# A change to a kernel

A Trainium2 kernel in raw Bass. Each change is traced through the code before it is run; then its result is given, and at the end why.

## The inputs

From the reference program:

~~~python
D_MODEL = 1024
BATCH = 1
SEQ = 512
DEPTH = 2
CHUNK = 64
NORM_EPS = 1e-6
L2_EPS = 1e-6
D_FF = 2816
MACARON_WEIGHT = 0.5
DN_HEADS = 4
DN_HEAD_DIM = 128
DN_WIDTH = DN_HEADS * DN_HEAD_DIM
CONV_K = 4
SWA_Q_HEADS = 8
SWA_KV_HEADS = 2
SWA_GROUP = SWA_Q_HEADS // SWA_KV_HEADS
SWA_HEAD_DIM = 64
SWA_Q_WIDTH = SWA_Q_HEADS * SWA_HEAD_DIM
SWA_KV_WIDTH = SWA_KV_HEADS * SWA_HEAD_DIM
SWA_WINDOW = 128
WINDOW_CHUNKS = SWA_WINDOW // CHUNK
ROPE_THETA = 10000.0
MIX_SPLIT_SIZES = (DN_WIDTH, DN_WIDTH, DN_WIDTH, DN_WIDTH, DN_HEADS, DN_HEADS,
                   SWA_Q_WIDTH, SWA_KV_WIDTH, SWA_KV_WIDTH, D_MODEL, D_MODEL)
MIX_IN_WIDTH = sum(MIX_SPLIT_SIZES)
kernel_name = "hybrid_gdn_swa_macaron_block"
_drawn_inputs = setup_inputs
def setup_inputs(seed: int = 0) -> dict:
    key = jax.random.key(seed)
    ks = jax.random.split(key, 24)
    f32 = jnp.float32
    def dense(k, fan_in, fan_out):
        return jax.random.normal(k, (DEPTH, fan_in, fan_out), f32) * fan_in ** -0.5
    def gain(k, n):
        return 1.0 + 0.02 * jax.random.normal(k, (DEPTH, n), f32)
    dt = jnp.exp(jax.random.uniform(ks[10], (DEPTH, DN_HEADS), f32, math.log(1e-3), math.log(1e-1)))
    return {
        "x": jax.random.normal(ks[0], (BATCH, SEQ, D_MODEL), f32),
        "ffn1_pre_norm": gain(ks[1], D_MODEL),
        "ffn1_w_in": dense(ks[2], D_MODEL, 2 * D_FF),
        "ffn1_w_out": dense(ks[3], D_FF, D_MODEL),
        "ffn1_post_norm": gain(ks[4], D_MODEL),
        "mix_pre_norm": gain(ks[5], D_MODEL),
        "mix_w_in": dense(ks[6], D_MODEL, MIX_IN_WIDTH),
        "dn_conv_w": jax.random.normal(ks[7], (DEPTH, CONV_K, 3 * DN_WIDTH), f32) * CONV_K ** -0.5,
        "dn_a_log": jnp.log(jax.random.uniform(ks[8], (DEPTH, DN_HEADS), f32, 1.0, 16.0)),
        "dn_dt_bias": dt + jnp.log(-jnp.expm1(-dt)),
        "dn_out_norm": gain(ks[9], DN_HEAD_DIM),
        "swa_sinks": jax.random.normal(ks[11], (DEPTH, SWA_Q_HEADS), f32),
        "w_branch_a": dense(ks[12], DN_WIDTH, D_MODEL),
        "w_branch_b": dense(ks[13], SWA_Q_WIDTH, D_MODEL),
        "mix_w_out": dense(ks[14], D_MODEL, D_MODEL),
        "mix_post_norm": gain(ks[15], D_MODEL),
        "ffn2_pre_norm": gain(ks[16], D_MODEL),
        "ffn2_w_in": dense(ks[17], D_MODEL, 2 * D_FF),
        "ffn2_w_out": dense(ks[18], D_FF, D_MODEL),
        "ffn2_post_norm": gain(ks[19], D_MODEL),
    }
def setup_inputs(seed=0):
    import zlib
    import numpy as np
    out = dict(_drawn_inputs(seed))
    spreads = {}
    factors = {'ffn1_post_norm': 2.955,
     'dn_out_norm': 8.839,
     'swa_sinks': 8.0,
     'ffn2_pre_norm': 4.145,
     'ffn2_post_norm': 16.281,
     'mix_post_norm': 3.0}
    for name, (base, spread) in spreads.items():
        noise = np.random.default_rng([zlib.crc32(name.encode()), seed]).standard_normal(out[name].shape)
        drawn = base * np.exp(spread * noise) if base else spread * noise
        out[name] = jnp.asarray(drawn.astype(out[name].dtype))
    for name, factor in factors.items():
        out[name] = (out[name] * factor).astype(out[name].dtype)
    return out
~~~

## The kernel

This version passes the check below. Parts that the changes do not touch are left out, as marked.

~~~python
import concourse.bass as bass
from concourse import mybir
from contextlib import ExitStack
DEPTH, SEQ, D, FF = 2, 512, 1024, 2816
P = 128
KT = D // P
FT = FF // P
TT = SEQ // P
CH = 64
NCH = SEQ // CH
H = 4
EPS = 1e-6
DK_SCALE = float(P) ** -0.5
SWA_SCALE = float(CH) ** -0.5
RING = 4
RAWS = 2
A_CHUNKS = KT // 2
# ... lines 18 to 28 left out
LAYER_TILES = 2 * FFN_TILES + M_TILES
# ... lines 30 to 32 left out
GROUPS = FT // 2
FIRST, FINAL = 1, GROUPS - 1
UNITS = 7
FAST = FINAL * UNITS
# ... lines 37 to 43 stand in the diff
def ends(L, n):
    return L == DEPTH - 1 and n == 2
def m_unit(j):
    return UNIT_M + (4 * j if j < 16 else 64 + 2 * (j - 16) if j < 20 else 72 + 4 * (j - 20) if j < 48 else 184 + (j - 48))
# ... lines 48 to 151 left out
    seen, use = {b: 0 for b in (2, 3, 4, 5, 6, 7)}, {}
# ... lines 153 to 169 left out
    def at(self, layer, n):
        return layer * self.per + (n + self.grant)
def trunk(nc, wstream, swstream, xin, xtin, par, gpost, consts, rope, out):
# ... lines 173 to 175 left out
    with ctx:
# ... lines 177 to 179 left out
        def at(name, shape, off, dt=f32):
            return nc.alloc_sbuf_tensor_at(name, shape, dt, offset=base + int(off))
        X_AT, HHI_AT, HLO_AT = 0, 16 * kb, 60 * kb
# ... lines 183 to 185 left out
        uhi = at("uhi", [P, KT, SEQ], 104 * kb, f32r)
        ulo = at("ulo", [P, KT, SEQ], 120 * kb, f32r)
# ... lines 188 to 190 left out
        tmp = at("tmp", [P, 6, SEQ], 184 * kb)
# ... lines 192 to 204 left out
        rb = small("rb", SEQ)
# ... lines 206 to 221 left out
        S = at("S", [P, H, P], 48 * kb)
# ... lines 223 to 244 left out
        hf = at("hf", [P, FT, SEQ], HLO_AT)
        uf = at("uf", [P, KT, SEQ], 76 * kb)
# ... lines 247 to 271 left out
        ps = ctx.enter_context(nc.psum_tensor("ps", [P, 8 * SEQ], f32))
        def bank(b, lo=0, n=SEQ, p0=0, p1=P):
            return ps[p0:p1, b * SEQ + lo:b * SEQ + lo + n]
# ... lines 275 to 277 left out
        def sem(name, per, grant=0):
            return Signal(ctx.enter_context(nc.semaphore(name)), per, grant)
# ... lines 280 to 283 left out
        tile_read = sem("tile_read", LAYER_TILES, 8)
# ... lines 285 to 287 left out
        xt_in = [sem(f"xt_in{i}", 0) for i in range(KT)]
        half_in, half_hi, half_lo = sem("half_in", 0), sem("half_hi", 0), sem("half_lo", 0)
        diag_done, rb_made, rb_out = sem("diag_done", 0), sem("rb_made", 0), sem("rb_out", 0)
        silu_scaled, h_scaled = sem("silu_scaled", 0), sem("h_scaled", 0)
# ... lines 292 to 304 left out
        u_hi = sem("u_hi", 48, 16)
        u_lo = sem("u_lo", 48, 16)
        m_read = sem("m_read", 38)
        ff_tanh = sem("ff_tanh", 4)
        h_hi = sem("h_hi", 2 * FT)
        h_lo = sem("h_lo", 2 * FT)
        w_in = [[sem(f"w_in{i}_{a}", 16 * FINAL) for a in range(2)] for i in range(4)]
# ... lines 312 to 318 stand in the diff
        gate1, gate2, y22_done, y21_done, h1_done, h2_done = \
            (sem(n, 2 * FINAL) for n in ("gate1", "gate2", "y22_done", "y21_done", "h1_done", "h2_done"))
        gs1_done, gs2_done, hs_done = sem("gs1_done", 0), sem("gs2_done", 0), sem("hs_done", 0)
# ... lines 322 to 417 left out
        def pc(layer, col, n=1):
# ... lines 419 to 423 left out
        def turned_at(h, k, lo=0, n=2 * P):
            return bank(4 * h + 2 * (k // 4) + k % 2, (k % 4) // 2 * 2 * P + lo, n)
        def stage_gain(st, L, k):
            return pc(L, G_PRE[st] + k)
        block = ctx.enter_context(nc.Block())
        @block.sync
        def _(sp):
            def load_xt(k):
                sp.dma_start(xT[:, k, :], xtin[k]).then_inc(xt_in[k].h, 16)
            sp.dma_start(prm[:, 0:KT], par[:, 0:KT]).then_inc(g0_in.h, 16)
# ... lines 434 to 440 left out
            sp.dma_start(prm[:, KT:], par[:, KT:]).then_inc(par_in.h, 16)
            sp.dma_start(con[:, 0:P], consts[:, 0:P]).then_inc(id_in.h, 16)
            for k in range(6, KT):
# ... lines 444 to 456 left out
            def ffn(L, f):
                c, unit = CHUNK_A[f], UNIT_A[f]
                load(L, c, c)
                for g in range(FIRST, GROUPS):
# ... lines 461 to 464 left out
                    else:
                        sp.wait_ge(*of_unit(unit_done, L, f, unit_no(g, Q_A) - LO_SLOTS))
                    load_part(L, f, g, W_11, whole(f, g, Q_A))
                    if g == 1:
                        if (L, f) == (0, 0):
                            sp.wait_ge(u_lo.h, u_lo.at(0, 0))
# ... lines 471 to 474 left out
                        sp.wait_ge(*of_group(sum3, L, f, g - 1))
                    load_part(L, f, g, W_12, r12[:, :, :])
                    if g == 1:
# ... lines 478 to 484 stand in the diff
                    load_part(L, f, g, W_22, r22[g % 2])
                    if g == 1:
                        sp.wait_ge(gemm_done.h, gemm_done.at(L, unit + 8))
                    else:
                        sp.wait_ge(*of_unit(unit_done, L, f, unit_no(g, Q_A2) - LO_SLOTS))
                    load_part(L, f, g, W_21, whole(f, g, Q_A2))
# ... lines 491 to 498 left out
            for L in range(DEPTH):
                ffn(L, 0)
                for j in range(M_CHUNKS):
                    load(L, CHUNK_M + j, CHUNK_M + j, 512 if j + 3 in HALVES else 1024)
                    if j == 12:
# ... lines 504 to 507 left out
                        for a in range(2):
                            h = slice(CH * a, CH * a + CH)
# ... lines 510 to 527 left out
        def _(pe):
# ... lines 529 to 543 left out
            def first_group(L, st, c):
                for h in range(2):
                    u0, cols = 16 * (st - 1) + 8 * h, slice(2 * P * h, 2 * P * h + 2 * P)
                    for s in range(4):
                        if h == 0:
                            pe.wait_ge(split_done.h, split_done.at(L, c + s + 1))
                        for pair in ((0, 1), (2, 3)) if s == 0 else (range(4),):
                            for i in range(2):
                                k = 2 * s + i
                                pe.wait_ge(u_lo.h, u_lo.at(L, u0 + k + 1))
                                for m in pair:
                                    if h == 0 and k == 0:
                                        pe.wait_ge(u_lo.h, u_lo.at(L, u0 + (3, 4, 7, 8)[m]))
# ... lines 557 to 564 left out
            def head_group():
                for s in range(4):
                    for i in range(2):
# ... lines 568 to 575 left out
                        pe.wait_ge(u_lo.h, u_lo.at(0, 2 * (k + 1) - 16))
# ... lines 577 to 590 left out
            def out_stage(L, n, c, kn, shi, slo, before):
                def part(k, t):
# ... lines 593 to 616 left out
                part(end[0], 3).then_inc(gemm_done.h, 1)
                for k in end[1:]:
                    last = part(k, 2)
# ... lines 620 to 622 left out
                for k in end[1:]:
                    last = part(k, 3)
# ... lines 625 to 627 left out
            def chunk(L, c, s, outs, ks, bhi, blo, k0, kn, before=None):
                pe.wait_ge(split_done.h, split_done.at(L, c + 1))
                for m, o in enumerate(outs):
                    if before is not None:
                        before(m)
                    for i, k in enumerate(ks):
                        last = mm3(o, s, i * len(outs) + m, bhi[:, k, :], blo[:, k, :], k == k0, k == kn - 1)
                    last.then_inc(gemm_done.h, 1)
            def tokens_of(u, k):
                if u in (Q_D, Q_B, Q_C, Q_C2):
                    i = {Q_D: S_3, Q_B: S_2, Q_C: S_1, Q_C2: S_4}[u]
                    return chi[i][:, k, :], clo[i][:, k, :]
                row = {Q_A: 0, Q_A2: 4, Q_D2: 4}[u] + k
                cols = slice(2 * P, 4 * P) if u == Q_D2 else slice(0, 2 * P)
                return uhi[:, row, cols], ulo[:, row, cols]
            def product(f, g, u):
                hi, lo = operand(f, g, u)
                b = role(g, {Q_A: 0, Q_D: 3, Q_B: 1, Q_A2: 0, Q_C: 2, Q_D2: 3, Q_C2: 2}[u])
                for i in range(2):
                    o = bank(b, 2 * P * i, 2 * P)
                    for k in range(4):
                        lh, ll = hi[:, k, i * P:(i + 1) * P], lo[:, k, i * P:(i + 1) * P]
                        bhi, blo = tokens_of(u, k)
                        pe.matmul(o, lh, bhi, start=u in (Q_A, Q_D) and i == 0 and k == 0, stop=False, skip_group_check=True)
                        pe.matmul(o, lh, blo, start=False, stop=False, skip_group_check=True)
                        last = pe.matmul(o, ll, bhi, start=False, stop=True, skip_group_check=True)
                return last
            def fast_group(L, f, g):
                def combined(i):
# ... lines 657 to 662 stand in the diff
                if g == 2:
                    pe.wait_ge(tile_read.h, tile_read.at(L, TILE_A[f] + 4))
                elif g > 2:
                    pe.wait_ge(*of_group(gate1, L, f, g - 2))
                product(f, g, Q_A).then_inc(unit_done.h, 1)
                pe.wait_ge(*of_unit(unit_lo, L, f, unit_no(g, Q_D)))
                combined(S_3)
                if g > 2:
                    pe.wait_ge(*of_group(y21_done, L, f, g - 2))
                product(f, g, Q_D).then_inc(unit_done.h, 1)
                pe.wait_ge(*of_unit(unit_lo, L, f, unit_no(g, Q_B)))
                combined(S_2)
                pe.wait_ge(*of_move(SEED_B, L, f, g))
                product(f, g, Q_B).then_inc(unit_done.h, 1)
                pe.wait_ge(*of_unit(unit_lo, L, f, unit_no(g, Q_A2)))
                product(f, g, Q_A2).then_inc(unit_done.h, 1)
                pe.wait_ge(*of_unit(unit_lo, L, f, unit_no(g, Q_C)))
                combined(S_1)
                pe.wait_ge(*of_move(SEED_C, L, f, g))
                product(f, g, Q_C).then_inc(unit_done.h, 1)
                pe.wait_ge(*of_unit(unit_lo, L, f, unit_no(g, Q_D2)))
                pe.wait_ge(*of_move(KEPT_D, L, f, g))
                product(f, g, Q_D2).then_inc(unit_done.h, 1)
                pe.wait_ge(*of_unit(unit_lo, L, f, unit_no(g, Q_C2)))
                combined(S_4)
                pe.wait_ge(*of_group(y22_done, L, f, g))
                product(f, g, Q_C2).then_inc(unit_done.h, 1)
# ... lines 690 to 709 left out
            def mixer(L):
# ... lines 711 to 914 left out
                for j in range(3, 48):
# ... lines 916 to 927 left out
                    elif j >= 40:
                        grp, i = (j - 40) // 2, j % 2
                        y = (ybhi, yblo) if grp < 2 else (yahi, yalo)
                        def before(m, grp=grp, i=i):
                            if i == 0 and grp == 0:
                                pe.wait_ge(m_read.h, m_read.at(L, 34 + m + 1))
                            elif i == 0:
                                pe.wait_ge(tile_read.h, tile_read.at(L, TILE_M + 4 * grp + m - 4 + 1))
# ... lines 936 to 940 left out
                def before_out(k, b):
# ... lines 942 to 945 left out
                    else:
                        pe.wait_ge(tile_read.h, tile_read.at(L, TILE_M + 12 + b + 1))
# ... lines 948 to 954 left out
        def _(act):
            def split(s, slot_free, cols=1024):
                act.wait_ge(raw_ready[s].h, slot_free[0])
                act.wait_ge(gemm_done.h, slot_free[1])
                act.activation(whi[:, s, 0:cols], raw[:, s % RAWS, 0:cols], ACT.Copy).then_inc(hi_done.h, 1)
# ... lines 960 to 990 left out
            def u_round(L, st, h):
                for k in range(KT):
                    act.wait_ge(turned.h, turned.at(L, 8 * (st - 1) + 4 * h + 3 + k // 4))
                    if k >= 2:
                        act.wait_ge(u_lo.h, u_lo.at(L, 16 * (st - 1) + 8 * h + k - 1))
                    act.activation(uhi[:, k, 2 * P * h:2 * P * h + 2 * P], turned_at(h, k), ACT.Copy, scale=stage_gain(st, L, k)) \
# ... lines 997 to 1023 left out
            def unit_round(L, f, g, u):
                n = unit_no(g, u)
                if u in (Q_A, Q_A2, Q_C2):
                    i = {Q_A: W_11, Q_A2: W_21, Q_C2: W_22}[u]
                    act.wait_ge(*of_part(i, L, f, g))
                else:
                    act.wait_ge(*of_group({Q_D: sum3, Q_B: sum22, Q_C: sum11, Q_D2: sum4}[u], L, f, g))
                if n >= HI_SLOTS:
                    act.wait_ge(*of_unit(unit_done, L, f, n - HI_SLOTS))
                elif n == 0 and (L, f) == (0, 0):
# ... lines 1034 to 1045 stand in the diff
                act.wait_ge(*of_unit(unit_done, L, f, unit_no(g, Q_A)))
                if g == 2:
                    free_of_first(L, f)
# ... lines 1049 to 1057 stand in the diff
                act.wait_ge(*of_unit(unit_done, L, f, unit_no(g, Q_B)))
                if g > 2:
                    act.wait_ge(*of_group(h1_done, L, f, g - 2))
                act.activation(bank(role(g, 2)), bank(role(g, 1)), ACT.Copy).then_inc(moved.h, 1)
                act.activation(tmp[:, 0, :], bank(role(g, 1)), ACT.Copy).then_inc(moved.h, 1)
# ... lines 1063 to 1068 stand in the diff
                else:
                    act.wait_ge(*of_unit(unit_done, L, f, unit_no(g, Q_A2)))
                    act.activation(tmp[:, 4, :], bank(role(g, 0)), ACT.Tanh, scale=0.5).then_inc(tanh_done.h, 1)
            def second_tanh(L, f, g):
                if (L, f) == (0, 0):
                    act.wait_ge(gs2_done.h, g)
                else:
                    act.wait_ge(*of_group(y21_done, L, f, g))
                if g > 1:
                    act.wait_ge(*of_group(h2_done, L, f, g - 1))
                act.activation(tmp[:, 5, :], tmp[:, 0, :], ACT.Tanh, scale=0.5).then_inc(tanh_done.h, 1)
            def first_out(L, f):
# ... lines 1081 to 1087 stand in the diff
            def h_round(L, f, k):
                free = {0: Q_D, 1: Q_B, 2: Q_C, 3: Q_C2}.get(k // 4, Q_C2)
                act.wait_ge(*of_unit(unit_done, L, f, unit_no(FINAL, free)))
                if k < 2:
                    act.wait_ge(tile_read.h, tile_read.at(L, TILE_A[f] + 4))
                else:
                    act.wait_ge(*of_group(h2_done, L, f, k // 2))
                act.activation(hhi[:, k, :], hf[:, k, :], ACT.Copy, scale=0.5).then_inc(h_hi.h, 1)
            def ffn(L, f):
                ub, last = UNIT_A[f] + 4 * A_CHUNKS, CHUNK_A[f] + A_CHUNKS
                def out_split(i):
                    c = last + i
                    if i < 4:
# ... lines 1101 to 1121 stand in the diff
                    unit_round(L, f, g, Q_D2)
                    unit_round(L, f, g, Q_C2)
                    keep_b(L, f, g)
# ... lines 1125 to 1127 left out
                    first_tanh(L, f, g)
                    if g < FINAL:
                        unit_round(L, f, g + 1, Q_A)
                        unit_round(L, f, g + 1, Q_D)
                    else:
                        out_split(0)
                        out_split(1)
                        second_tanh(L, f, g)
                        out_split(2)
                        h_round(L, f, 2)
                for i in range(3, B_CHUNKS):
                    out_split(i)
                    h_round(L, f, i)
                    if i == 13 and f == 0:
                        act.activation(bab[:, :].rearrange("p (k c) -> p k c", c=16)[:, :, 0:8], pc(L, C_BA, 64).rearrange("p (k c) -> p k c", c=8),
                                       ACT.Copy).then_inc(ba_hi.h, 1)
                boundary(L, 2 * f, CHUNK_A[f] + A_CHUNKS + B_CHUNKS, ub + B_CHUNKS - LAST)
            def mixer(L):
                def ready(step, b):
                    act.wait_ge(misc[b].h, misc[b].at(L, USE[step, b] + 1))
                def do(step):
                    k = step[0]
                    if k == "evac" and step[1] < 38:
# ... lines 1151 to 1155 left out
                        if i >= 22:
                            act.activation(gates[:, i - 22, :], bank(b), ACT.Tanh, scale=0.5).then_inc(m_read.h, 1)
                        else:
# ... lines 1159 to 1166 left out
                            act.activation(dst, chunks(bank(b)) if 12 <= i < 16 else bank(b), ACT.Copy).then_inc(m_read.h, 1)
                    elif k == "conv":
# ... lines 1169 to 1173 left out
                        act.activation(tmp[:, 4 + i % 2, :], cv[:, h, 0:SEQ], ACT.Copy, scale=pc(L, C_CONV + 4 * i)).then_inc(tap0.h, 1)
                    elif k == "silu":
                        i = step[1]
                        act.wait_ge(conv_done.h, conv_done.at(L, i + 1))
                        act.activation(tmp[:, i % 2, :], tmp[:, 4 + i % 2, :], ACT.Tanh, scale=0.5).then_inc(c_tanh.h, 1)
# ... lines 1179 to 1234 left out
                    elif k == "invp":
# ... lines 1236 to 1238 left out
                        act.activation(block_cols(Pm[:, 8 * i:8 * i + 8, :], lev, 0), half_cols(bank(b, 0, 256), lev),
                                       ACT.Copy).then_inc(misc_out[b].h, 1)
                    elif k == "zcp":
# ... lines 1242 to 1246 left out
                        act.activation(Zf[CH:P, :, CH:P], Z[CH:P, :, :], ACT.Copy).then_inc(zf_copied.h, 1)
# ... lines 1248 to 1284 left out
                    elif k == "sc":
# ... lines 1286 to 1291 left out
                        for b4 in range(4):
                            last = act.activation(pexp[n % 2][:, b4, 0:w], bank(5, b4 * P, w), ACT.Exp, bias=mneg[:, b4:b4 + 1],
                                                  scale=SWA_SCALE, accum_out=sm[:, b4:b4 + 1])
# ... lines 1295 to 1308 left out
                    elif k == "so":
                        t = step[1]
                        if t:
                            ready(step, 7)
                            for h in range(H):
                                last = act.activation(tmp[:, 2, h * P:(h + 1) * P], bank(7, h * P, P), ACT.Copy,
                                                      scale=exs[:, 4 * t + h:4 * t + h + 1])
# ... lines 1316 to 1394 left out
        def _(dve):
            dve.sem_inc(split_done.h, 4)
            dve.sem_inc(tile_read.h, 8)
# ... lines 1398 to 1408 left out
            def y_mean(L, n, t):
                w = 1.0 if n == 1 else 4.0
                dve.wait_ge(ysq_done.h, ysq_done.at(L, 4 * n + t + 1))
                dve.tensor_scalar(msy[:, t:t + 1], ssy[:, t:t + 1], w / D, w * EPS, ALU.mult, ALU.add).then_inc(msy_done.h, 1)
# ... lines 1413 to 1423 left out
            def x_add(L, n, t):
# ... lines 1425 to 1427 left out
                for half in range(2):
                    dve.wait_ge(yg_done.h, yg_done.at(L, 8 * n + 2 * t + half + 1))
                    xt = x[:, t, half * SEQ:(half + 1) * SEQ]
                    dve.scalar_tensor_tensor(xt, slot_of(t, half), ry[:, t:t + 1], xt, ALU.mult, ALU.add).then_inc(x_new.h, 1)
            def x_mean(L, st, t):
                dve.wait_ge(xsq_done.h, xsq_done.at(L, 4 * (st - 1) + t + 1))
                dve.tensor_scalar(msx[:, t:t + 1], ssx[:, t:t + 1], 1.0 / D, EPS, ALU.mult, ALU.add).then_inc(msx_done.h, 1)
            def u_rest(L, st, h):
                for k in range(KT):
                    c = slice(2 * P * h, 2 * P * h + 2 * P)
                    dve.wait_ge(u_hi.h, u_hi.at(L, 16 * (st - 1) + 8 * h + k + 1))
                    dve.scalar_tensor_tensor(ulo[:, k, c], turned_at(h, k), stage_gain(st, L, k), uhi[:, k, c].bitcast(f32), ALU.mult,
                                             ALU.subtract).then_inc(u_lo.h, 1)
# ... lines 1441 to 1470 left out
            def sum_3(L, f, g):
                dve.wait_ge(*of_part(W_12, L, f, g))
                dve.wait_ge(*of_part(W_22, L, f, g))
                if g > 1:
                    dve.wait_ge(*of_unit(unit_done, L, f, unit_no(g, Q_D) - LO_SLOTS))
                dve.tensor_tensor(whole(f, g, Q_D), r12[:, :, :], r22[g % 2], ALU.add).then_inc(sum3.h, 1)
            def sum_11(L, f, g):
                dve.wait_ge(*of_part(W_11, L, f, g))
                dve.wait_ge(*of_part(W_12, L, f, g))
                if g > 1:
                    dve.wait_ge(*of_unit(unit_done, L, f, unit_no(g, Q_C) - LO_SLOTS))
                dve.tensor_tensor(whole(f, g, Q_C), r12[:, :, :], whole(f, g, Q_A), ALU.add).then_inc(sum11.h, 1)
            def sum_22(L, f, g):
                dve.wait_ge(*of_group(sum11, L, f, g))
                dve.wait_ge(*of_part(W_22, L, f, g))
                if g > 1:
                    dve.wait_ge(*of_unit(unit_done, L, f, unit_no(g, Q_B) - LO_SLOTS))
                else:
                    dve.wait_ge(gemm_done.h, gemm_done.at(L, UNIT_A[f] + 4))
                dve.tensor_tensor(whole(f, g, Q_B), whole(f, g, Q_C), r22[g % 2], ALU.add).then_inc(sum22.h, 1)
            def sum_4(L, f, g):
                dve.wait_ge(*of_group(sum22, L, f, g))
                dve.wait_ge(*of_part(W_21, L, f, g))
                if g > 1:
                    dve.wait_ge(*of_unit(unit_done, L, f, unit_no(g, Q_D2) - LO_SLOTS))
                else:
                    dve.wait_ge(gemm_done.h, gemm_done.at(L, UNIT_A[f] + 16))
                dve.tensor_tensor(whole(f, g, Q_D2), whole(f, g, Q_B), whole(f, g, Q_A2), ALU.add).then_inc(sum4.h, 1)
            def unit_rest(L, f, g, u):
                hi, lo = operand(f, g, u)
                dve.wait_ge(*of_unit(unit_hi, L, f, unit_no(g, u)))
                if u == Q_C2:
                    if g == 1:
                        dve.wait_ge(gemm_done.h, gemm_done.at(L, UNIT_A[f] + 4))
                    else:
                        dve.wait_ge(*of_unit(unit_done, L, f, unit_no(g, u) - LO_SLOTS))
                dve.tensor_tensor(lo, whole(f, g, u), hi.bitcast(f32), ALU.subtract).then_inc(unit_lo.h, 1)
# ... lines 1508 to 1524 stand in the diff
                dve.wait_ge(c_hi.h, c_hi.at(L, 4 * f + i + 1))
                dve.tensor_tensor(clo[i][:, :, :], cf[i][:, :, :], chi[i][:, :, :].bitcast(f32), ALU.subtract).then_inc(c_lo.h, 1)
            def y22(L, f, g):
                dve.wait_ge(*of_unit(unit_done, L, f, unit_no(g, Q_C)))
                dve.wait_ge(*of_move(KEPT_D, L, f, g))
                dve.tensor_tensor(tmp[:, 1, :], bank(role(g, 2)), tmp[:, 1, :], ALU.subtract).then_inc(y22_done.h, 1)
            def y21(L, f, g):
                dve.wait_ge(*of_unit(unit_done, L, f, unit_no(g, Q_D2)))
                dve.wait_ge(*of_move(KEPT_R, L, f, g))
                dve.tensor_tensor(tmp[:, 0, :], bank(role(g, 3)), tmp[:, 0, :], ALU.subtract).then_inc(y21_done.h, 1)
                if (L, f) == (0, 0):
                    dve.wait_ge(*of_group(y21_done, L, f, g))
                    dve.tensor_tensor(wide(tmp[:, 0, :]), wide(tmp[:, 0, :]), rb_half(1), ALU.mult).then_inc(gs2_done.h, 1)
            def rb_half(i):
                return rb[:, 256 * i:256 * i + 256].rearrange("p (a c) -> p a c", a=1).to_broadcast([P, 2, 256])
            def scaled_a(L, f, g):
                dve.wait_ge(*of_unit(unit_done, L, f, unit_no(g, Q_A2)))
                dve.tensor_tensor(wide(tmp[:, 2, :]), wide(bank(role(g, 0))), rb_half(0), ALU.mult).then_inc(gs1_done.h, 1)
            def first_gate(L, f, g):
                dve.wait_ge(*of_tanh(1, L, f, g))
                source = tmp[:, 2, :] if (L, f) == (0, 0) else bank(role(g, 0))
                dve.scalar_tensor_tensor(tmp[:, 4, :], tmp[:, 4, :], 1.0, source, ALU.add, ALU.mult).then_inc(gate1.h, 1)
            def h_half(g, i):
                return hf[:, 2 * g:2 * g + 2, 256 * i:256 * i + 256]
            def first_h(L, f, g):
                dve.wait_ge(*of_unit(unit_done, L, f, unit_no(g, Q_C2)))
                dve.wait_ge(*of_group(gate1, L, f, g))
                if (L, f) == (0, 0):
                    dve.tensor_tensor(wide(tmp[:, 4, :]), wide(tmp[:, 4, :]), wide(bank(role(g, 2))), ALU.mult).then_inc(hs_done.h, 1)
                    dve.wait_ge(hs_done.h, 2 * g - 1)
                    dve.tensor_tensor(h_half(g, 0), wide(tmp[:, 4, :]), rb_half(0), ALU.mult).then_inc(h1_done.h, 1)
                else:
                    dve.tensor_tensor(h_half(g, 0), wide(tmp[:, 4, :]), wide(bank(role(g, 2))), ALU.mult).then_inc(h1_done.h, 1)
            def second_h(L, f, g):
                dve.wait_ge(*of_tanh(2, L, f, g))
                dve.scalar_tensor_tensor(tmp[:, 5, :], tmp[:, 5, :], 1.0, tmp[:, 0, :], ALU.add, ALU.mult).then_inc(gate2.h, 1)
                dve.wait_ge(*of_group(gate2, L, f, g))
                if (L, f) == (0, 0):
                    dve.tensor_tensor(tmp[:, 5, :], tmp[:, 5, :], tmp[:, 1, :], ALU.mult).then_inc(hs_done.h, 1)
                    dve.wait_ge(hs_done.h, 2 * g)
                    dve.tensor_tensor(h_half(g, 1), wide(tmp[:, 5, :]), rb_half(1), ALU.mult).then_inc(h2_done.h, 1)
                else:
                    dve.tensor_tensor(h_half(g, 1), wide(tmp[:, 5, :]), wide(tmp[:, 1, :]), ALU.mult).then_inc(h2_done.h, 1)
            def first_out(L, f):
                if (L, f) == (0, 0):
# ... lines 1570 to 1592 stand in the diff
                   .then_inc(h_lo.h, 1)
            def ffn(L, f):
                last = CHUNK_A[f] + A_CHUNKS
# ... lines 1596 to 1621 stand in the diff
                    if g < FINAL:
                        sum_3(L, f, g + 1)
                        sum_11(L, f, g + 1)
# ... lines 1625 to 1627 left out
                    if (L, f) == (0, 0):
                        scaled_a(L, f, g)
                    first_gate(L, f, g)
                    y22(L, f, g)
                    if g < FINAL:
                        sum_22(L, f, g + 1)
                        unit_rest(L, f, g + 1, Q_A)
                    else:
                        split(L, last, last % RING)
                    y21(L, f, g)
                    if g < FINAL:
                        unit_rest(L, f, g + 1, Q_D)
                        sum_4(L, f, g + 1)
                    else:
                        split(L, last + 1, (last + 1) % RING)
                        first_h(L, f, g)
                        second_h(L, f, g)
# ... lines 1645 to 1655 left out
            def mixer(L):
# ... lines 1657 to 1662 left out
                def do(step):
# ... lines 1664 to 1670 left out
                    elif k == "gprep":
# ... lines 1672 to 1674 left out
                        dve.tensor_tensor(gb_t[:, :].rearrange("p (t c) -> p t c", c=4), bav[:, :, 4:8], dt, ALU.add).then_inc(g_dve.h, 1)
# ... lines 1676 to 1679 left out
                        dve.tensor_scalar(beta[:, :], beta[:, :], 0.5, 0.5, ALU.mult, ALU.add).then_inc(g_dve.h, 1)
# ... lines 1681 to 1688 left out
                    elif k == "evac" and step[1] >= 38:
# ... lines 1690 to 1692 left out
                        if i < 46:
# ... lines 1694 to 1697 left out
                            dve.scalar_tensor_tensor(m1[i // 4][:, i % 4, :], gates[:, 8 + i, :], 1.0, bank(b), ALU.add, ALU.mult) \
                               .then_inc(tile_read.h, 1)
                        else:
# ... lines 1701 to 1703 left out
                            dve.scalar_tensor_tensor(tmp[:, i % 4, :], gates[:, i, :], 1.0, bank(b), ALU.add, ALU.mult).then_inc(tile_read.h, 1)
                            if i % 4 == 3:
                                for q in range(i - 3, i + 1):
                                    dve.wait_ge(tile_read.h, tile_read.at(L, TILE_M + 8 + q + 1))
                                    dve.tensor_tensor(tmp[:, q % 4, :], tmp[:, q % 4, :], m1[q // 4][:, q % 4, :], ALU.add).then_inc(mg_done.h, 1)
# ... lines 1709 to 1732 left out
                    elif k == "lq":
                        dve.wait_ge(ssq_done.h, ssq_done.at(L, 4))
                        dve.tensor_scalar(eqs[:, :], ssq[:, :], P * EPS, 4 * P * EPS * EPS, ALU.mult, ALU.add).then_inc(eq_done.h, 1)
                        dve.wait_ge(eq_done.h, eq_done.at(L, 1))
                    elif k == "knorm":
                        dve.wait_ge(ssk_done.h, ssk_done.at(L, 4))
                        dve.tensor_scalar(msk[:, :], ssk[:, :], 0.25, EPS, ALU.mult, ALU.add).then_inc(msk_done.h, 1)
# ... lines 1740 to 1794 left out
                    elif k == "invd":
# ... lines 1796 to 1804 left out
                        for odd, v, b in zip((1, 0), (Z, Zt), bs):
                            p1 = CH if v is Zt and lev == TOP else P
                            part = block_cols(v[0:p1, s8, :], lev, odd)
# ... lines 1808 to 1821 left out
                    elif k == "rope":
# ... lines 1823 to 1832 left out
                        if i < 4:
                            dve.tensor_tensor(attn_in(i), chunks(swapped_at(i)), chunks(tmp[:, i % 2, :]), ALU.add).then_inc(roped.h, 1)
                        else:
                            dve.tensor_tensor(tmp[:, 0, :], swapped_at(i), tmp[:, 0, :], ALU.add).then_inc(k_roped.h, 1)
                    elif k == "sc":
# ... lines 1838 to 1843 left out
                        dve.tensor_tensor(mneg[:, 4:8], pc(L, C_SINK, 4), mneg[:, 0:4], ALU.add).then_inc(sc_max.h, 1)
# ... lines 1845 to 1888 left out
                    elif k == "on":
                        t = step[1]
                        dve.wait_ge(sso_done.h, sso_done.at(L, t + 1))
                        dve.scalar_tensor_tensor(mo[:, 4 * t:4 * t + 4], sso[:, 4 * t:4 * t + 4], 1.0 / P, eqs[:, 4 * t:4 * t + 4],
                                                 ALU.mult, ALU.add).then_inc(mo_done.h, 1)
# ... lines 1894 to 1903 left out
                    elif k == "zsilu":
                        i = step[1]
                        dve.wait_ge(z_tanh.h, z_tanh.at(L, i + 1))
                        dve.scalar_tensor_tensor(z[:, i, :], tmp[:, i % 2, :], 1.0, z[:, i, :], ALU.add, ALU.mult).then_inc(z_done.h, 1)
# ... lines 1908 to 1926 left out
            def head_rest(k):
                dve.wait_ge(u_hi.h, u_hi.at(0, 2 * (k + 1) - 16))
                dve.scalar_tensor_tensor(ulo[:, k, :], xT[:, k, :], stage_gain(0, 0, k), uhi[:, k, :].bitcast(f32), ALU.mult,
                                         ALU.subtract).then_inc(u_lo.h, 2)
# ... lines 1931 to 1939 left out
                head_rest(k)
            split(0, 2, 2)
            for k in range(6, KT):
# ... lines 1943 to 1951 stand in the diff
                linked[0] = 0
                ffn(L, 0)
                mixer(L)
# ... lines 1955 to 1957 left out
        def _(pool):
# ... lines 1959 to 1981 left out
            def mixer(L):
                def level_mask(i, lev):
                    s8 = slice(8 * i, 8 * i + 8)
                    pool.tensor_tensor(Cs[:, s8, :], NN[:, s8, 0:CH], many(con[:, K_LEV + 64 * (lev - LEVELS[0]):][:, 0:64], 8),
                                       ALU.mult).then_inc(c_done.h, 1)
                def do(step):
# ... lines 1988 to 2008 left out
                    elif k == "invp":
                        i, lev = step[1], step[2]
                        s8 = slice(8 * i, 8 * i + 8)
# ... lines 2012 to 2023 left out
                pool.wait_ge(u_lo.h, u_lo.at(L, 16))
# ... lines 2025 to 2028 left out
                for j in range(M_CHUNKS):
# ... lines 2030 to 2037 left out
                    if j == 47:
                        pool.wait_ge(mg_done.h, mg_done.at(L, 8))
                        pool.wait_ge(gemm_done.h, gemm_done.at(L, m_unit(44)))
                        pool.wait_ge(x_out.h, x_out.at(L, 16))
                        pool.wait_ge(x_out2.h, x_out2.at(L, 16))
                        pool.sem_inc(pool_begun.h, 1)
# ... lines 2044 to 2074 stand in the diff
ACT_LINKS = 2
POOL_LINKS = 1
def constants():
# ... lines 2078 to 2094 left out
    for n, lev in enumerate(LEVELS):
# ... lines 2096 to 2181 left out
~~~

## The check

Each version is built for the chip and then run in the instruction-level simulator with its race detector on. The run must end, and the outputs must be finite and agree with the reference within bounds. A version can fail by a data race, a semaphore race, a deadlock, NaN or inf, wrong values, a read of memory that it has not written, or a refusal by the build. The simulator fills memory that was never written with NaN and refuses most reads of bytes that still belong to an earlier tile.

## Change 1, to the kernel above

~~~diff
--- before.py
+++ after.py
@@ -37,7 +37,8 @@
 LO_SLOTS, HI_SLOTS = 8, 5
 Q_A, Q_D, Q_B, Q_A2, Q_C, Q_D2, Q_C2 = range(UNITS)
 W_11, W_12, W_22, W_21 = range(4)
-S_3, S_2, S_4, S_1 = range(4)
+S_3, S_2, S_1, S_4 = range(4)
+MADE = (1, 2, 4, 3)
 SEED_B, KEPT_D, SEED_C, KEPT_R = range(4)
 def unit_no(g, u):
     return UNITS * (g - 1) + u
@@ -312,7 +313,7 @@
         sum11, sum22 = sem("sum11", 2 * FINAL), sem("sum22", 2 * FINAL)
         sum3, sum4 = sem("sum3", 2 * FINAL), sem("sum4", 2 * FINAL)
         unit_hi, unit_lo, unit_done = sem("unit_hi", 2 * FAST), sem("unit_lo", 2 * FAST), sem("unit_done", 2 * FAST)
-        u_whole = sem("u_whole", 8)
+        u_whole, u_sum = sem("u_whole", 4), sem("u_sum", 4)
         c_sum, c_hi, c_lo = sem("c_sum", 8), sem("c_hi", 8), sem("c_lo", 8)
         moved = sem("moved", 8 * FINAL)
         tanh_done = sem("tanh_done", 4 * FINAL)
@@ -478,7 +479,8 @@
                         sp.wait_ge(gemm_done.h, gemm_done.at(L, unit))
                     elif g == 2:
                         sp.wait_ge(gemm_done.h, gemm_done.at(L, unit + 16))
-                        sp.wait_ge(u_whole.h, u_whole.at(L, 4 * f + 2))
+                        if (L, f) == (0, 0):
+                            sp.wait_ge(u_whole.h, u_whole.at(0, 1))
                     else:
                         sp.wait_ge(*of_unit(unit_lo, L, f, unit_no(g - 2, Q_C2)))
                         sp.wait_ge(*of_group(sum22, L, f, g - 2))
@@ -657,6 +659,7 @@
                     if g == 1:
                         pe.wait_ge(c_lo.h, c_lo.at(L, 4 * f + i + 1))
                 if g == 1:
+                    pe.wait_ge(u_whole.h, u_whole.at(L, 2 * f + 2))
                     for i in (1, 2):
                         pe.matmul(bank(role(g, i)), uhi[:, 4, 0:P], uhi[:, 4, :], start=True, stop=True, skip_group_check=True)
                 pe.wait_ge(*of_unit(unit_lo, L, f, unit_no(g, Q_A)))
@@ -1034,12 +1037,17 @@
                     act.wait_ge(u_lo.h, u_lo.at(0, 0))
                 else:
                     act.wait_ge(gemm_done.h, gemm_done.at(L, UNIT_A[f] + (0, 12, 12, 16, 16)[n]))
-                    if n == 4:
-                        act.wait_ge(u_whole.h, u_whole.at(L, 4 * f + 2))
+                    if n == 4 and (L, f) == (0, 0):
+                        act.wait_ge(u_whole.h, u_whole.at(0, 1))
                 act.activation(operand(f, g, u)[0], whole(f, g, u), ACT.Copy).then_inc(unit_hi.h, 1)
             def combined_round(L, f, i):
-                act.wait_ge(c_sum.h, c_sum.at(L, 4 * f + i + 1))
+                act.wait_ge(c_sum.h, c_sum.at(L, 4 * f + MADE[i]))
                 act.activation(chi[i][:, :, :], cf[i][:, :, :], ACT.Copy).then_inc(c_hi.h, 1)
+            def second_half_whole(L, f):
+                for k in range(KT):
+                    last = act.activation(uf[:, k, 256:512], turned_at(1, k), ACT.Copy, scale=stage_gain(2 * f, L, k))
+                    if k % 4 == 3:
+                        last.then_inc(u_whole.h, 1)
             def free_of_first(L, f):
                 act.wait_ge(tile_read.h, tile_read.at(L, TILE_A[f] + 4))
             def keep_a(L, f, g):
@@ -1049,9 +1057,7 @@
                 act.activation(bank(role(g, 1)), bank(role(g, 0)), ACT.Copy, scale=-1.0).then_inc(moved.h, 1)
             def keep_d(L, f, g):
                 act.wait_ge(*of_unit(unit_done, L, f, unit_no(g, Q_D)))
-                if g == 1:
-                    free_of_first(L, f)
-                else:
+                if g > 1:
                     act.wait_ge(*of_group(h2_done, L, f, g - 1))
                 act.activation(tmp[:, 1, :], bank(role(g, 3)), ACT.Copy).then_inc(moved.h, 1)
             def keep_b(L, f, g):
@@ -1063,6 +1069,8 @@
             def first_tanh(L, f, g):
                 if g > 1:
                     act.wait_ge(*of_group(h1_done, L, f, g - 1))
+                else:
+                    free_of_first(L, f)
                 if (L, f) == (0, 0):
                     act.wait_ge(gs1_done.h, g)
                     act.activation(tmp[:, 4, :], tmp[:, 2, :], ACT.Tanh, scale=0.5).then_inc(tanh_done.h, 1)
@@ -1081,7 +1089,7 @@
                 for i in range(2):
                     if (L, f) == (0, 0):
                         act.wait_ge(tile_read.h, tile_read.at(0, i + 1))
-                        act.activation(tmp[:, 4 + i, :], tmp[:, i, :], ACT.Tanh, scale=0.5).then_inc(ff_tanh.h, 1)
+                        act.activation(tmp[:, 4 + i, :], tmp[:, 2 + i, :], ACT.Tanh, scale=0.5).then_inc(ff_tanh.h, 1)
                     else:
                         act.wait_ge(gemm_done.h, gemm_done.at(L, UNIT_A[f] + 12 + 2 * i + 1))
                         act.activation(tmp[:, 4 + i, :], bank(2 * i), ACT.Tanh, scale=0.5).then_inc(ff_tanh.h, 1)
@@ -1101,21 +1109,35 @@
                         act.wait_ge(*of_unit(unit_done, L, f, unit_no(FINAL, (Q_A2, Q_C, Q_C, Q_C2)[i])))
                     split(c % RING, (turn(L, 16 * (c // RING + 1)), gemm_done.at(L, ub + max(i - 3, 0))))
                 unit_round(L, f, 1, Q_A)
+                if (L, f) != (0, 0):
+                    second_half_whole(L, f)
                 combined_round(L, f, S_3)
-                combined_round(L, f, S_2)
                 if (L, f) == (0, 0):
                     act.wait_ge(rb_made.h, 1)
                     act.activation(rb[:, :], bank(4), ACT.Copy).then_inc(rb_out.h, 1)
                 unit_round(L, f, 1, Q_D)
-                for g in range(FIRST, GROUPS):
-                    if g > 1:
-                        second_tanh(L, f, g - 1)
+                combined_round(L, f, S_2)
+                unit_round(L, f, 1, Q_B)
+                unit_round(L, f, 1, Q_A2)
+                keep_a(L, f, 1)
+                if (L, f) != (0, 0):
+                    first_out(L, f)
+                combined_round(L, f, S_1)
+                unit_round(L, f, 1, Q_C)
+                keep_d(L, f, 1)
+                keep_b(L, f, 1)
+                unit_round(L, f, 1, Q_D2)
+                combined_round(L, f, S_4)
+                unit_round(L, f, 1, Q_C2)
+                if (L, f) == (0, 0):
+                    first_out(L, f)
+                unit_round(L, f, 2, Q_A)
+                first_tanh(L, f, 1)
+                unit_round(L, f, 2, Q_D)
+                for g in range(2, GROUPS):
+                    second_tanh(L, f, g - 1)
                     unit_round(L, f, g, Q_B)
                     unit_round(L, f, g, Q_A2)
-                    if g == 1:
-                        combined_round(L, f, S_4)
-                        combined_round(L, f, S_1)
-                        first_out(L, f)
                     keep_a(L, f, g)
                     unit_round(L, f, g, Q_C)
                     keep_d(L, f, g)
@@ -1508,17 +1530,26 @@
             def part_of_u(i):
                 row, col = (0, 4, 0, 4)[i], (0, 0, 256, 256)[i]
                 return uf[:, row:row + 4, col:col + 256]
+            def whole_part(L, f, i):
+                part = slice(4 * (i % 2), 4 * (i % 2) + 4), slice(256 * (i // 2), 256 * (i // 2) + 256)
+                dve.wait_ge(u_lo.h, u_lo.at(L, 16 * (2 * f - 1) + 16))
+                dve.tensor_tensor(uf[:, part[0], part[1]], uhi[:, part[0], part[1]].bitcast(f32), ulo[:, part[0], part[1]].bitcast(f32),
+                                  ALU.add).then_inc((u_whole if i // 2 else u_sum).h, 1)
             def combine(L, f, i):
-                dve.wait_ge(u_whole.h, u_whole.at(L, 4 * f + (2, 3, 4, 3)[i]))
                 if i == S_3:
+                    dve.wait_ge(u_whole.h, u_whole.at(L, 2 * f + 1))
+                    dve.wait_ge(u_sum.h, u_sum.at(L, 2 * f + 1))
                     ins = dve.tensor_tensor(cf[S_3][:, :, :], part_of_u(0), part_of_u(2), ALU.subtract)
                 elif i == S_2:
-                    dve.wait_ge(c_sum.h, c_sum.at(L, 4 * f + S_3 + 1))
+                    dve.wait_ge(c_sum.h, c_sum.at(L, 4 * f + MADE[S_3]))
+                    dve.wait_ge(u_whole.h, u_whole.at(L, 2 * f + 2))
                     ins = dve.tensor_tensor(cf[S_2][:, :, :], cf[S_3][:, :, :], part_of_u(3), ALU.add)
                 elif i == S_1:
+                    dve.wait_ge(u_whole.h, u_whole.at(L, 2 * f + 2))
                     ins = dve.tensor_tensor(cf[S_1][:, :, :], part_of_u(2), part_of_u(3), ALU.subtract)
                 else:
-                    dve.wait_ge(c_sum.h, c_sum.at(L, 4 * f + S_2 + 1))
+                    dve.wait_ge(c_sum.h, c_sum.at(L, 4 * f + MADE[S_2]))
+                    dve.wait_ge(u_sum.h, u_sum.at(L, 2 * f + 2))
                     ins = dve.tensor_tensor(cf[S_4][:, :, :], part_of_u(1), cf[S_2][:, :, :], ALU.subtract)
                 ins.then_inc(c_sum.h, 1)
             def combined_rest(L, f, i):
@@ -1570,23 +1601,23 @@
                     dve.wait_ge(rb_out.h, 1)
                     for i in range(2):
                         dve.wait_ge(gemm_done.h, gemm_done.at(0, 12 + 2 * i + 1))
-                        dve.tensor_tensor(tmp[:, i, :], bank(2 * i), rb[:, :], ALU.mult).then_inc(tile_read.h, 1)
+                        dve.tensor_tensor(tmp[:, 2 + i, :], bank(2 * i), rb[:, :], ALU.mult).then_inc(tile_read.h, 1)
                     for i in range(2):
                         dve.wait_ge(ff_tanh.h, ff_tanh.at(0, i + 1))
-                        dve.scalar_tensor_tensor(tmp[:, i, :], tmp[:, 4 + i, :], 1.0, tmp[:, i, :], ALU.add, ALU.mult).then_inc(silu_scaled.h, 1)
+                        dve.scalar_tensor_tensor(tmp[:, 4 + i, :], tmp[:, 4 + i, :], 1.0, tmp[:, 2 + i, :], ALU.add, ALU.mult).then_inc(silu_scaled.h, 1)
                         dve.wait_ge(silu_scaled.h, i + 1)
                         dve.wait_ge(gemm_done.h, gemm_done.at(0, 12 + 2 * i + 2))
-                        dve.tensor_tensor(tmp[:, 2 + i, :], tmp[:, i, :], bank(2 * i + 1), ALU.mult).then_inc(h_scaled.h, 1)
+                        dve.tensor_tensor(tmp[:, 4 + i, :], tmp[:, 4 + i, :], bank(2 * i + 1), ALU.mult).then_inc(h_scaled.h, 1)
                     for i in range(2):
                         dve.wait_ge(h_scaled.h, i + 1)
-                        dve.tensor_tensor(hf[:, i, :], tmp[:, 2 + i, :], rb[:, :], ALU.mult).then_inc(tile_read.h, 1)
+                        dve.tensor_tensor(hf[:, i, :], tmp[:, 4 + i, :], rb[:, :], ALU.mult).then_inc(tile_read.h, 1)
                     return
                 for i in range(2):
                     dve.wait_ge(ff_tanh.h, ff_tanh.at(L, 2 * f + i + 1))
-                    dve.scalar_tensor_tensor(tmp[:, i, :], tmp[:, 4 + i, :], 1.0, bank(2 * i), ALU.add, ALU.mult).then_inc(tile_read.h, 1)
+                    dve.scalar_tensor_tensor(tmp[:, 4 + i, :], tmp[:, 4 + i, :], 1.0, bank(2 * i), ALU.add, ALU.mult).then_inc(tile_read.h, 1)
                     dve.wait_ge(gemm_done.h, gemm_done.at(L, UNIT_A[f] + 12 + 2 * i + 2))
                     dve.wait_ge(tile_read.h, tile_read.at(L, TILE_A[f] + 2 * i + 1))
-                    dve.tensor_tensor(hf[:, i, :], tmp[:, i, :], bank(2 * i + 1), ALU.mult).then_inc(tile_read.h, 1)
+                    dve.tensor_tensor(hf[:, i, :], tmp[:, 4 + i, :], bank(2 * i + 1), ALU.mult).then_inc(tile_read.h, 1)
             def h_rest(L, f, k):
                 dve.wait_ge(h_hi.h, h_hi.at(L, f * FT + k + 1))
                 dve.scalar_tensor_tensor(hlo[:, k, :], hf[:, k, :], 0.5, hhi[:, k, :].bitcast(f32), ALU.mult, ALU.subtract) \
@@ -1596,26 +1627,43 @@
                 sum_11(L, f, 1)
                 unit_rest(L, f, 1, Q_A)
                 sum_3(L, f, 1)
+                if (L, f) != (0, 0):
+                    whole_part(L, f, 0)
                 combine(L, f, S_3)
                 sum_22(L, f, 1)
                 combine(L, f, S_2)
                 combined_rest(L, f, S_3)
+                unit_rest(L, f, 1, Q_D)
+                if (L, f) != (0, 0):
+                    whole_part(L, f, 1)
                 combine(L, f, S_4)
+                sum_4(L, f, 1)
+                unit_rest(L, f, 1, Q_B)
                 combined_rest(L, f, S_2)
+                unit_rest(L, f, 1, Q_A2)
                 combine(L, f, S_1)
-                unit_rest(L, f, 1, Q_D)
-                sum_4(L, f, 1)
-                for g in range(FIRST, GROUPS):
-                    if g > 1:
-                        first_h(L, f, g - 1)
+                combined_rest(L, f, S_1)
+                unit_rest(L, f, 1, Q_C)
+                unit_rest(L, f, 1, Q_D2)
+                combined_rest(L, f, S_4)
+                unit_rest(L, f, 1, Q_C2)
+                y22(L, f, 1)
+                first_out(L, f)
+                sum_11(L, f, 2)
+                unit_rest(L, f, 2, Q_A)
+                sum_3(L, f, 2)
+                if (L, f) == (0, 0):
+                    scaled_a(L, f, 1)
+                first_gate(L, f, 1)
+                y21(L, f, 1)
+                sum_22(L, f, 2)
+                unit_rest(L, f, 2, Q_D)
+                sum_4(L, f, 2)
+                for g in range(2, GROUPS):
+                    first_h(L, f, g - 1)
                     unit_rest(L, f, g, Q_B)
                     unit_rest(L, f, g, Q_A2)
-                    if g > 1:
-                        second_h(L, f, g - 1)
-                    else:
-                        combined_rest(L, f, S_4)
-                        combined_rest(L, f, S_1)
-                        first_out(L, f)
+                    second_h(L, f, g - 1)
                     unit_rest(L, f, g, Q_C)
                     unit_rest(L, f, g, Q_D2)
                     unit_rest(L, f, g, Q_C2)
@@ -1943,9 +1991,13 @@
                 head_rest(k)
             x_mean(0, 0, 0)
             x_mean(0, 0, 1)
+            whole_part(0, 0, 0)
+            whole_part(0, 0, 2)
             split(0, 3, 3)
             x_mean(0, 0, 2)
             x_mean(0, 0, 3)
+            whole_part(0, 0, 3)
+            whole_part(0, 0, 1)
             dve.wait_ge(par_in.h, 16)
             dve.wait_ge(con_in.h, 16)
             for L in range(DEPTH):
@@ -2044,31 +2096,18 @@
                         pool.dma_start(x[:, :, :], x_home).then_inc(x_back.h, 16)
                         pool.wait_ge(misc_out[4].h, misc_out[4].at(L, USE[("otr", TT - 1), 4] + 1))
                         load_gain(L, 1)
-            def whole_u(L, f):
-                st = 2 * f
-                for i, (row, col) in enumerate(((0, 0), (0, 256), (4, 256), (4, 0))):
-                    if i == 0:
-                        pool.wait_ge(u_lo.h, u_lo.at(L, 16 * (st - 1) + 8))
-                    elif i == 1:
-                        pool.wait_ge(u_lo.h, u_lo.at(L, 16 * (st - 1) + 16))
-                    part = slice(row, row + 4), slice(col, col + 256)
-                    pool.tensor_tensor(uf[:, part[0], part[1]], uhi[:, part[0], part[1]].bitcast(f32), ulo[:, part[0], part[1]].bitcast(f32),
-                                       ALU.add).then_inc(u_whole.h, 1)
             pool.wait_ge(x_in[TT - 1].h, 16)
             load_gain(0, 0)
             for t in range(TT):
                 x_power(0, 0, t)
-            whole_u(0, 0)
             for L in range(DEPTH):
                 boundary(L, 0)
                 mixer(L)
                 boundary(L, 1)
-                whole_u(L, 1)
                 pool.wait_ge(yg_done.h, yg_done.at(L, 16))
                 load_gain(L, 2)
                 boundary(L, 2)
                 if L < DEPTH - 1:
-                    whole_u(L + 1, 0)
                     pool.wait_ge(yg_done.h, yg_done.at(L, 24))
                     load_gain(L + 1, 0)
 DVE_LINKS = 100
~~~

### Trace

1. Hunks in order.
 - `S_1`/`S_4` swap to 2 and 3; `MADE = (1, 2, 4, 3)`.
 - `u_whole` goes to 4 per layer; `u_sum` is new, 4 per layer.
 - SP: the g == 2 load into `r22[0]` waits `u_whole` 1, and only in (0, 0).
 - PE: g == 1 waits `u_whole.at(L, 2 * f + 2)` before the two set-up matmuls.
 - ACT: unit 4's `u_whole` wait narrows to (0, 0); `combined_round` uses `MADE`; `second_half_whole` reads PSUM banks 4-7 and writes `uf`; `free_of_first` moves from `keep_d` to `first_tanh`; the first tanh source moves to `tmp` rows 2, 3; group 1 is unrolled.
 - DVE: `whole_part`, new waits in `combine`, `first_out` on `tmp` rows 2-5, group 1 unrolled, four `whole_part` calls in the head.
 - Pool: `whole_u` removed.

2. `combine` order and counts. DVE issues S_3, S_2, S_4, S_1, giving `c_sum` 1, 2, 3, 4. `MADE` by index is S_3:1, S_2:2, S_1:4, S_4:3. ACT rounds run S_3, S_2, S_1, S_4, so `c_hi` is 1, 2, 3, 4. DVE rests follow the same order and wait `4 * f + i + 1`, which is 1..4. PE's `c_lo` waits use the same indices with D, B, C, C2. All agree.

3. `u_whole` and `u_sum`. In (0, 0) the calls are 0, 2, 3, 1. `i // 2` sends 2 and 3 to `u_whole`, 0 and 1 to `u_sum`: two each. Elsewhere ACT increments `u_whole` at k = 3 and k = 7, DVE `u_sum` twice. Totals reach 4 per layer. L=1, f=0 waits 5 and 6, which matches. Two engines increment `u_whole`, but ACT's first increment is in (0, 1), after a whole FFN whose PE and DVE work waited for value 2, and SP's wait for 1 gated loads which that FFN needed. No semaphore race follows.

4. Slices. `whole_part` i=0 gives rows 0-3, cols 0-255; i=1 rows 4-7, cols 0-255; i=2 rows 0-3, cols 256-511; i=3 rows 4-7, cols 256-511. `part_of_u` has the same four. S_3 uses 0 and 2 (`u_sum` 1, `u_whole` 1), S_2 uses 3, S_4 uses 1, S_1 uses 2 and 3. Each wait covers its bytes, ACT's k = 3 increment included.

5. `whole_part` waits `u_lo.at(L, 16 * (2 * f - 1) + 16)`. For (0, 0) that is 16, and eight `head_rest` increments of 2 make 16 before the calls. For (0, 1) it is 48; for (1, 0) it is 64 = 48 + 16. The old Pool code waited for the same final value or less. The DVE read-after-write into `combine` goes through `u_sum` or `u_whole`.

6. Were the removed `u_whole` waits protecting rows 0-3, cols 256-511 of `uhi`/`ulo`? In (0, 0) part 2 reads them and is the first `u_whole` increment, so waiting for 1 suffices. Elsewhere parts 0 and 1 read only cols 0-255, and the second half comes from PSUM. `gemm_done` + 16 remains for the matmul reads. Closed as far as those addresses can be inferred; the declarations are left out.

7. Who can overwrite banks 4-7 during `second_half_whole`? `turned_at(1, k)` gives banks 4, 5, 4, 5, 6, 7, 6, 7. The next PE writes are the g == 1 matmuls, now behind `u_whole.at(L, 2 * f + 2)`, and the later products follow on the same queue. `first_out` reads banks 0-3 for the first group. Closed by that wait.

8. Can ACT and DVE read one bank together? `u_round` at k = 7 waits for DVE through k = 5. DVE's k = 6 (bank 6) and k = 7 (bank 7) may be outstanding. ACT then runs `unit_round(L, f, 1, Q_A)`, which waits on W_11 and `gemm_done` + 0, and `second_half_whole` has no `u_lo` wait. Its k = 4 reads bank 6. The Trainium skill says that even two reads from different engines on one bank and quadrant collide if simultaneous. Between them ACT does a 1024-element copy and four 256-element PSUM reads (about 0.83 ns per element plus a fixed part, well over 2 µs), against two DVE reads of 256 elements. Overlap is improbable in time, though no printed line forbids it. The tail of `boundary` and SP's first gate are left out. This stays an open risk; the bytes themselves are only read.

9. Are `uf` bytes free when ACT writes them? `uf` spans 76-92 KiB, which is rows 8-15 of `hf`. `turned` required the finished residual of the previous stage, and `gemm_done` + 0 covers earlier matmuls. The new `hf` rows 8-9 come with g = 4, long after `c_sum` 4.

10. Deadlock, group 1, not (0, 0).
 - ACT does Q_A, the second half, then waits `c_sum` 1. DVE's `combine(S_3)` needs `u_whole` 1 and `u_sum` 1, both available.
 - DVE then does `sum_22`, S_2, rest S_3, rest D. ACT's Q_D needs `sum3`, already made.
 - DVE part 1, S_4, `sum_4`, rest B: ACT's S_2 round and Q_B need `c_sum` 2 and `sum22`, both earlier.
 - `keep_a` needs PE's Q_A: `unit_lo` 1 and `u_whole`. ACT's `first_out` needs only `gemm_done`.
 - ACT's S_1 round needs `c_sum` 4, and DVE's `combine(S_1)` stands before its rest of S_1.
 - `keep_d` needs Q_D (`c_lo` 1, `unit_lo` 2); `keep_b` needs Q_B (`c_lo` 2, SEED_B). Q_D2 follows, then S_4 and Q_C2.
 - `y22` needs Q_C: SEED_C is `keep_b`, already issued. PE's Q_C2 waits `y22_done`, which comes next.
 No cycle.

11. (0, 0). ACT's `first_out` waits `tile_read` from DVE's `first_out`. ACT reaches it after Q_C2's hi; DVE reaches it after Q_C2's rest and `y22`. ACT's `first_tanh` then waits `gs1_done`, and DVE issues `scaled_a(1)` after `first_out`, `sum_11(2)`, rest Q_A(2), `sum_3(2)`. ACT does Q_A(2) before `first_tanh`, so rest Q_A(2) is met. `rb_out` precedes Q_D's hi as before. No cycle.

12. Counter order. `unit_hi` and `unit_lo` both run A, D, B, A2, C, D2, C2, then A, D of group 2, as `range(UNITS)` numbers them. `moved` runs `keep_a`, `keep_d`, two of `keep_b`, giving SEED_B, KEPT_D, SEED_C, KEPT_R. Loop trips g = 2 and g = 10 keep their old sequence, since `first_h`/`second_h` of g - 1 remain.

13. `tmp` rows. `keep_d` and `keep_b` now write rows 1 and 0 before `first_out` ends. The new `first_out` uses rows 2-5 only, so the dropped wait is not needed there. `y22` keeps its result in row 1 and `y21` in row 0, both untouched by `first_out`. `first_tanh` writes row 4 after `free_of_first`; `second_tanh` writes row 5 later on the same engine. `scaled_a` writes row 2 after `ff_tanh` confirmed ACT's reads. In (0, 0) the in-place steps wait `silu_scaled` and `h_scaled`; otherwise `tile_read`. Closed.

14. Values. `first_out` computes (tanh + 1) × source × the second bank as before. `uf` from `turned_at` × gain equals hi + lo up to rounding. `stage_gain(2 * f, L, k)` selects the layer's own pre-norm; the layout of `G_PRE` is left out. The swap of `chi`/`clo`/`cf` indices is consistent in `tokens_of` through names. Whether a `cf` buffer shares bytes with `tmp` is left out.

15. Pool removal. Where `whole_u(L, 1)` and `whole_u(L + 1, 0)` stood, Pool's next step waits `yg_done`; the mixer begins with its wait on `u_lo.at(L, 16)`. No remaining wait counts Pool increments of `u_whole`.

16. Weighing. Counters, slices, row lifetimes and the unrolled order close. The riskiest new access is ACT's read of banks 4-7: against PE it is closed by `pe.wait_ge(u_whole.h, u_whole.at(L, 2 * f + 2))`; against DVE's last two reads it rests on timing. The forecast is a pass, with a bank conflict as the main alternative.

Verdict before the run: it passes the check (chance of passing: 66 in 100).

### Result

The version failed with a data race.

~~~text
PsumBankConflict: PSUM bank conflict (core 0): Activation READ(ps) and the earlier DVE READ(ps) both use PSUM bank 6, partitions 0-31, and nothing orders them: the earlier instruction is DVE instruction #709 and engine Activation is only synchronized with DVE instructions through #708.
Prior Instruction I-21643 : DVE TensorScalarPtr wait:S[u_hi]>=47 out=[dt.float32r@ulo_53_set+3328:[[4096, 128], [1, 256]]] in=[dt.float32@ps_set+3328:[[4096, 128], [1, 256]], dt.float32@prm_61_set+14:[[447, 128], [1, 1]], dt.float32@uhi_52_set+3328:[[4096, 128], [1, 256]]] op0=AluOpType.mult reverse0=False op1=AluOpType.subtract reverse1=False apply_transpose=False is_tensor_scalar_addr=False is_scalar_tensor_tensor=True is_tensor_tensor_scan=False negate_second_output=False  update:S[u_lo]++1
Current Instruction I-17576 : ACT Activation out=[dt.float32@uf_125_set+2304:[[4096, 128], [1, 256]]] in=[dt.float32@ps_set+3072:[[4096, 128], [1, 256]], 0, dt.float32@prm_61_set+12:[[447, 128], [1, 1]], 0] func=ActivationFunctionType.Copy 
~~~

## Trying a fix

Step 8 found it. `u_hi`>=47 is DVE's k = 6 read (#709); ACT's read at ps+3072 is k = 4, also bank 6, ordered only through #708, k = 5. `second_half_whole` must wait for all 16 `u_lo` increments of its stage, which covers bank 7 too.

~~~diff
--- before.py
+++ after.py
@@ -1045,4 +1045,5 @@
                 act.activation(chi[i][:, :, :], cf[i][:, :, :], ACT.Copy).then_inc(c_hi.h, 1)
             def second_half_whole(L, f):
+                act.wait_ge(u_lo.h, u_lo.at(L, 16 * (2 * f - 1) + 16))
                 for k in range(KT):
                     last = act.activation(uf[:, k, 256:512], turned_at(1, k), ACT.Copy, scale=stage_gain(2 * f, L, k))
~~~

The wait is for 48 in (0, 1) and 64 in (1, 0), the count that `whole_part` uses, so DVE's k = 6 and k = 7 reads end before ACT reads any bank from 4 to 7. DVE makes these increments before its `ffn`, without waiting for `u_whole`, so no cycle appears, and no count changes. What remains is a fault hidden behind this one, such as an overlap of `uf` or `tmp` with mixer buffers in left-out lines. Chance of passing: 83 in 100.

The patched version passed the check.

The run confirms that the added wait ends the conflict; the patched version was not run on a chip. The patch cures the fault with slightly more order than needed: k = 0 to 3 read banks 4 and 5, so they give up an overlap with DVE's last two reads, and a wait from k = 4 on would do. "before ACT reads any bank from 4 to 7" holds for `second_half_whole` alone: `u_round` reads those banks earlier. Where `u_rest` is called is left out, so that DVE makes the increments before its `ffn` cannot be read from the printed lines; that the patched run ended agrees with it.

## Why change 1 failed

The rule that decides the case comes from the message and from the Trainium skill's page on PSUM: two engines on one bank and quadrant must be ordered, even read against read.

Before the change Pool built `uf` from SBUF, so ACT's last reads of the turned values in these banks were those of `u_round`, whose `u_lo` wait keeps it clear of DVE's read of the same bank.

On a chip an overlap would raise `PSUM_COLLISION` and mostly give wrong data. The intervening ACT work makes overlap unlikely but does not exclude it (not run).

The trace in hindsight. Step 8 found the exact pair, but left it as "an open risk" because "Overlap is improbable in time". That assumed that elapsed time can stand in for a semaphore.

The race detector asks for an ordering. Step 8 names the waits that `unit_round(L, f, 1, Q_A)` adds, on W_11 and on `gemm_done`. SP's gate for that part is left out, but the message shows that neither wait covers the DVE read.

Step 16 carried the same error into a forecast of a pass, although a missing order is reported however far apart the two reads run. Steps 2, 3, 4 and 12, on the counters and the slices, hold, and the patched version passed without a change to them.

To carry over. When a change gives an engine a new PSUM read, find for each bank and quadrant it touches the last access before it and the first access after it by every other engine, and the waits that order each pair. If nothing orders a pair, count it as a conflict even for two reads, whatever the estimated time between them.
